# A change to a kernel

A Trainium2 kernel in Tile for eight cores. Each change is traced through the code before it is run; then its result is given, and at the end why.

## The inputs

From the reference program:

~~~python
D_MODEL = 1024
BATCH = 1
SEQ = 512
DEPTH = 1
HEAD_DIM = 64
D_MIX = D_MODEL
D_MOBA = D_MIX // 2
D_RET = D_MIX - D_MOBA
N_HEADS_MOBA = D_MOBA // HEAD_DIM
N_HEADS_RET = D_RET // HEAD_DIM
N_PROJ = 3 * D_MOBA + 4 * D_RET
MOBA_BLOCK = 256
MOBA_TOPK = 3
Q_BLOCK = 128
RET_CHUNK = 256
REL_BUCKETS = 32
REL_MAX_DIST = 128
ROPE_BASE = 10000.0
D_FF = ((8 * D_MODEL // 3 + 255) // 256) * 256
CONV_WIDTH = 3
EPS = 1e-6
NEG = -1e30
kernel_name = 'hybrid_moba_retention_block'
_drawn_inputs = setup_float32
def setup_float32(seed: int = 0) -> dict:
    key = jax.random.key(0)
    ks = jax.random.split(key, 12)
    L = DEPTH
    def nrm(k, shape, scale):
        return jax.random.normal(k, shape, jnp.float32) * scale
    return {
        'x': nrm(ks[0], (BATCH, SEQ, D_MODEL), 1.0),
        'norm_mix_pre': 1.0 + nrm(ks[1], (L, D_MODEL), 0.05),
        'w_in': nrm(ks[2], (L, D_MODEL, N_PROJ), D_MODEL ** -0.5),
        'rel_bias': nrm(ks[3], (REL_BUCKETS, N_HEADS_MOBA), 0.5),
        'w_out': nrm(ks[4], (L, D_MIX, D_MODEL), D_MIX ** -0.5),
        'norm_mix_post': 1.0 + nrm(ks[5], (L, D_MODEL), 0.05),
        'norm_ffn_pre': 1.0 + nrm(ks[6], (L, D_MODEL), 0.05),
        'w_up': nrm(ks[7], (L, D_MODEL, 2 * D_FF), D_MODEL ** -0.5),
        'conv_w': nrm(ks[8], (L, CONV_WIDTH, 2 * D_FF), CONV_WIDTH ** -0.5),
        'conv_b': nrm(ks[9], (L, 2 * D_FF), 0.02),
        'w_down': nrm(ks[10], (L, D_FF, D_MODEL), D_FF ** -0.5),
        'norm_ffn_post': 1.0 + nrm(ks[11], (L, D_MODEL), 0.05),
    }
def setup_float32(seed=0):
    import zlib
    import numpy as np
    out = dict(_drawn_inputs(seed))
    spreads = {}
    factors = {'conv_b': 3.396}
    for name, (base, spread) in spreads.items():
        noise = np.random.default_rng([zlib.crc32(name.encode()), seed]).standard_normal(out[name].shape)
        drawn = base * np.exp(spread * noise) if base else spread * noise
        out[name] = __import__('jax').numpy.asarray(drawn.astype(out[name].dtype))
    for name, factor in factors.items():
        out[name] = (out[name] * factor).astype(out[name].dtype)
    return out
def setup_inputs():
    return {k: jnp.asarray(v).astype(jnp.bfloat16) for k, v in setup_float32(0).items()}
~~~

## The kernel

This version passes the check below.

~~~python
import math
import ml_dtypes
import numpy as np
import concourse.bass as bass
from concourse import mybir
A = mybir.AluOpType
F = mybir.ActivationFunctionType
AX = mybir.AxisListType
BF = mybir.dt.bfloat16
F32 = mybir.dt.float32
E = mybir.EngineType
GROUPS = [list(range(8))]
EPS = 1e-6
MT = (128, 128, 96)
def input_shard_spec():
    return {"rel_bias": (None, ("core_a", "core_b", "hbm"))}
def _consts():
    bf = ml_dtypes.bfloat16
    n = np.arange(512)
    nf = np.maximum(n, 1).astype(np.float32)
    large = 16 + (np.log(nf / np.float32(16)) / np.float32(math.log(8.0)) * np.float32(16)).astype(np.int32)
    bucket = np.where(n < 16, n, np.minimum(large, 31))
    onehot = np.zeros((33, 640), np.float32)
    for u in range(640):
        onehot[bucket[511 - u] if u <= 511 else 32, u] = 1.0
    inv = np.float32(10000.0) ** (-np.arange(0, 64, 2, dtype=np.float32) / np.float32(64))
    ang = np.arange(512, dtype=np.float32)[None, :] * inv[:, None].astype(np.float32)
    cos, sin = np.cos(ang).astype(np.float64), np.sin(ang).astype(np.float64)
    tab = np.zeros((8, 128, 1024))
    for h in range(8):
        lg = math.log(1.0 - 2.0 ** (-5.0 - h))
        qd = np.exp((n - 256) * lg)[None, :]
        kd = np.exp((256 - n) * lg)[None, :] / 8
        tab[h, :, :512] = np.concatenate([cos * qd, cos * qd, cos * kd, cos * kd], 0)
        tab[h, :, 512:] = np.concatenate([sin * qd, sin * qd, sin * kd, sin * kd], 0)
    rot = np.zeros((128, 128), np.float32)
    for b in (0, 64):
        for m in range(32):
            rot[b + m + 32, b + m] = -1.0
            rot[b + m, b + m + 32] = 1.0
    ident = np.eye(128, dtype=np.float32)
    flip = ident[::-1].copy()
    p = np.arange(128)
    mask = (p[None, :] >= p[:, None]).astype(np.float32)
    quad = (p[:, None] % 32 == p[None, :] % 32).astype(np.float32)
    sel = (np.arange(4)[:, None] == p[None, :] // 32).astype(np.float32)
    mats = np.concatenate([ident, flip, rot, mask], 1)
    return mats.astype(bf), onehot.astype(bf), tab.astype(bf), quad, sel.astype(bf)
def kernel(tc, ins, outs):
    nc = tc.nc
    out = outs[0]
    x = ins["x"][0]
    w_in, w_out, w_up, w_down = ins["w_in"][0], ins["w_out"][0], ins["w_up"][0], ins["w_down"][0]
    mats_np, onehot_np, tab_np, quad_np, sel_np = _consts()
    mats_d = nc.inline_tensor(mats_np, name="mats")
    onehot_d = nc.inline_tensor(onehot_np, name="onehot")
    tab_d = nc.inline_tensor(tab_np, name="tabs")
    quad_d = nc.inline_tensor(quad_np, name="quadm")
    sel_d = nc.inline_tensor(sel_np, name="selm")
    r_dram = nc.dram_tensor("r_scratch", [640], BF)
    pid = nc.sync.partition_id()
    pidg = nc.gpsimd.partition_id()
    with tc.sbuf_pool(name="sb", bufs=1) as sb, tc.psum_pool(name="pt", bufs=2) as ppt, tc.psum_pool(name="pm", bufs=6) as ppm:
        def S(shape, dt, name):
            return sb.tile(shape, dt, name=name)
        def MM():
            return ppm.tile([128, 512], F32, name="mm")
        def TP():
            return ppt.tile([128, 1024], BF, name="tp")
        def load(eng, dst, s):
            eng.dma_start(out=dst, in_=s)
        bulk = []
        def bulk_load(dst, s):
            d = nc.sync.dma_start(out=dst, in_=s)
            if len(bulk) >= 3:
                tc.add_manual_dep(d.ins, bulk[-3].ins.name, mybir.DependencyInfo(mybir.DependencyClass.Sync, mybir.DependencyReason.SCHED_ONLY))
            bulk.append(d)
        start = tc.manual_schedule(engines={E.PE, E.Activation, E.DVE, E.SP, E.Pool})
        start.__enter__()
        mats = S([128, 512], BF, "mats")
        nc.scalar.dma_start(out=mats[:], in_=mats_d[:])
        oneh = S([33, 640], BF, "oneh")
        nc.scalar.dma_start(out=oneh[:], in_=onehot_d[:])
        nc.scalar.preload_act_table_set("natural_log_exp_and_others")
        ident, flip, rot, cmask = (mats[:, 128 * i:128 * i + 128] for i in range(4))
        wz = S([128, 512], BF, "wz")
        nc.vector.memset(wz[:], 0.0)
        rb = S([33, 1], BF, "rb")
        nc.vector.memset(rb[:], -1e30)
        eps = S([128, 1], F32, "eps")
        nc.vector.memset(eps[:], EPS)
        prow = S([8, 128], BF, "prow")
        xs = []
        for i in range(4):
            t = S([128, 1024], BF, f"xs{i}")
            load(nc.sync, t[:], x[i * 128:(i + 1) * 128, :])
            xs.append(t)
            if i == 0:
                load(nc.sync, prow[:], ins["norm_mix_pre"][0].rearrange("(k p) -> k p", p=128))
            if i == 1:
                load(nc.sync, rb[0:32, :], ins["rel_bias"][:, :])
        win = S([128, 8, 7, 64], BF, "win")
        wiv = w_in.rearrange("(k p) (g c) -> p k g c", p=128, c=512)
        for k in range(8):
            load(nc.sync, win[:, k], wiv[:, k, :, bass.ds(pid * 64, 64)])
        tab = S([128, 1024], BF, "tab")
        load(nc.sync, tab[:], tab_d[:][bass.ds(pid, 1)].rearrange("o p f -> (o p) f"))
        hb = S([128, 512], BF, "hb")
        base = r_dram[:]
        hb_src = bass.AP(base.tensor, base.offset, [[1, 128], [1, 512]])
        def rsqrt(dst, src, tmp):
            nc.scalar.activation(tmp, src, F.Ln, bias=eps[:])
            nc.scalar.activation(dst, tmp, F.Exp, scale=-0.5)
        def warm(n, ps=None):
            ps = MM() if ps is None else ps
            for _ in range(n):
                nc.tensor.matmul(ps[:], lhsT=wz[:, 0:128], rhs=wz[:], start=True, stop=True)
        warm(6)
        pc = TP()
        nc.tensor.transpose(pc[:, 0:8], prow[:], ident[0:8, 0:8])
        gcol = S([128, 16], F32, "gcol")
        nc.vector.tensor_copy(out=gcol[:, 0:8], in_=pc[:, 0:8])
        gb = S([128, 8, 128], BF, "gb")
        nc.gpsimd.tensor_copy(out=gb[:], in_=gcol[:, 0:8].unsqueeze(2).to_broadcast([128, 8, 128]))
        quad = S([128, 128], F32, "quad")
        load(nc.gpsimd, quad[:], quad_d[:])
        sel = S([4, 128], BF, "sel")
        load(nc.gpsimd, sel[:], sel_d[:])
        gp = S([4, 2, 256], BF, "gp")
        load(nc.gpsimd, gp[:, 0], ins["norm_mix_post"][0].rearrange("(q c) -> q c", q=4))
        load(nc.gpsimd, gp[:, 1], ins["norm_ffn_post"][0].rearrange("(q c) -> q c", q=4))
        xres = S([128, 2, 256], BF, "xres")
        xv = x.rearrange("(h s) (q c) -> q s h c", h=2, q=4)
        for q in range(4):
            load(nc.gpsimd, xres[32 * q:32 * q + 32], xv[q][bass.ds(pidg * 32, 32)])
        prow2 = S([8, 128], BF, "prow2")
        load(nc.gpsimd, prow2[:], ins["norm_ffn_pre"][0].rearrange("(k p) -> k p", p=128))
        cwrow = S([4, 2, 352], BF, "cwrow")
        cwv = ins["conv_w"][0].rearrange("j (g n) -> j g n", g=2)
        cbv = ins["conv_b"].rearrange("j (g n) -> j g n", g=2)
        load(nc.gpsimd, cwrow[0:3], cwv[:, :, bass.ds(pidg * 352, 352)])
        load(nc.gpsimd, cwrow[3:4], cbv[:, :, bass.ds(pidg * 352, 352)])
        hT0 = S([128, 8, 512], BF, "hT0")
        ssq = S([128, 4], F32, "ssq")
        lnv = S([128, 4], F32, "lnv")
        rstd = S([128, 4], F32, "rstd")
        junk = S([128, 1024], BF, "junk")
        def norm_x(h):
            for i in (2 * h, 2 * h + 1):
                nc.scalar.activation(junk[:], xs[i][:], F.Square, scale=1.0 / 32, accum_out=ssq[:, i:i + 1])
            rsqrt(rstd[:, 2 * h:2 * h + 2], ssq[:, 2 * h:2 * h + 2], lnv[:, 2 * h:2 * h + 2])
            for i in (2 * h, 2 * h + 1):
                nc.vector.tensor_scalar(out=xs[i][:], in0=xs[i][:], scalar1=rstd[:, i:i + 1], scalar2=None, op0=A.mult)
        def trans_x(*tiles):
            for i in tiles:
                tp = TP()
                for k in range(8):
                    nc.tensor.transpose(tp[:, k * 128:(k + 1) * 128], xs[i][:, k * 128:(k + 1) * 128], ident)
                nc.vector.tensor_tensor(out=hT0[:, :, i * 128:(i + 1) * 128], in0=tp[:].rearrange("p (k s) -> p k s", k=8), in1=gb[:], op=A.mult)
        Tp = [None, None]
        VG = [None, None]
        def proj(h, ks):
            if Tp[h] is None:
                Tp[h], VG[h] = MM(), MM()
            hs_ = slice(256 * h, 256 * h + 256)
            for k in ks:
                st, sp = k == 0, k == 7
                nc.tensor.matmul(Tp[h][:, 256:512], lhsT=win[:, k, 3:5, :], rhs=hT0[:, k, hs_], start=st, stop=sp, skip_group_check=True)
                nc.tensor.matmul(Tp[h][:, 0:256], lhsT=win[:, k, 0:2, :], rhs=hT0[:, k, hs_], start=False, stop=sp, skip_group_check=True)
                for ii in range(2):
                    i = 2 * h + ii
                    lh = hT0[:, k, i * 128:(i + 1) * 128]
                    nc.tensor.matmul(VG[h][:, ii * 192:ii * 192 + 64], lhsT=lh, rhs=win[:, k, 2, :], start=st and ii == 0, stop=sp, skip_group_check=True)
                    nc.tensor.matmul(VG[h][:, ii * 192 + 64:ii * 192 + 192], lhsT=lh, rhs=win[:, k, 5:7, :], start=False, stop=sp, skip_group_check=True)
        qm, km = S([128, 512], BF, "qm"), S([128, 512], BF, "km")
        qr, kr = S([128, 512], BF, "qr"), S([128, 512], BF, "kr")
        for w in (qm, km, qr, kr):
            nc.gpsimd.memset(w[64:128, :], 0.0)
        vv = S([128, 4, 128], BF, "vv")
        mx, sm, ri = S([128, 4], F32, "mx"), S([128, 4], F32, "sm"), S([128, 4], F32, "ri")
        mv = S([128, 4], F32, "mv")
        lny, ry = S([128, 4], F32, "lny"), S([128, 4], F32, "ry")
        sil = S([128, 4, 64], F32, "sil")
        yn = S([128, 4, 64], BF, "yn")
        yR = [S([128, 8, 32], BF, f"yR{h}") for h in range(2)]
        a_mark = {}
        def scores(sp, c0, i, start):
            n = 128 * (i + 1)
            nc.tensor.matmul(sp[:, c0:c0 + n], lhsT=flip, rhs=hb[:, 512 - n:512], start=start, stop=False, skip_group_check=True)
            nc.tensor.matmul(sp[:, c0:c0 + n], lhsT=qm[:, i * 128:(i + 1) * 128], rhs=km[:, 0:n], start=False, stop=True, skip_group_check=True)
            return sp[:, c0:c0 + n]
        def transP(i, P, eng):
            n = 128 * (i + 1)
            tp = TP()
            for j in range(i + 1):
                a_mark[f"PT{i // 2}"] = nc.tensor.transpose(tp[:, j * 128:(j + 1) * 128], P[:, j * 128:(j + 1) * 128], ident)
            PT = S([128, n], BF, f"PT{i}")
            if eng == "a":
                nc.scalar.activation(PT[:], tp[:, 0:n], F.Copy)
            else:
                nc.vector.tensor_copy(out=PT[:], in_=tp[:, 0:n])
            return PT
        def attention(h):
            hs_ = slice(256 * h, 256 * h + 256)
            i0, i2 = 2 * h, slice(2 * h, 2 * h + 2)
            T, V = Tp[h], VG[h]
            V3 = V[:, 0:384].rearrange("p (i c) -> p i c", i=2)
            raw = S([128, 256], BF, f"raw{h}")
            nc.scalar.activation(raw[:], T[:, 256:512], F.Copy)
            nc.scalar.activation(qm[0:64, hs_], T[0:64, 0:256], F.Copy, scale=0.125)
            yield "raw"
            gc, e = S([128, 2, 64], F32, f"gc{h}"), S([128, 2, 64], F32, f"ge{h}")
            nc.vector.tensor_scalar(out=gc[:], in0=V3[:, :, 128:192], scalar1=-80.0, scalar2=None, op0=A.max)
            nc.scalar.activation(e[:], gc[:], F.Exp, scale=-1.0)
            nc.scalar.activation(e[:], e[:], F.Ln, bias=1.0)
            nc.scalar.activation(e[:], e[:], F.Exp, scale=-1.0)
            nc.gpsimd.tensor_tensor(out=sil[:, i2], in0=gc[:], in1=e[:], op=A.mult)
            yield "gate"
            m1, m2 = S([128, 256], BF, f"m1{h}"), S([128, 256], BF, f"m2{h}")
            nc.vector.tensor_tensor(out=m1[:], in0=raw[:], in1=tab[:, 256 * h:256 * h + 256], op=A.mult)
            sw = MM()
            nc.tensor.matmul(sw[:, 0:256], lhsT=rot, rhs=raw[:], start=True, stop=True)
            nc.vector.tensor_tensor(out=m2[:], in0=sw[:, 0:256], in1=tab[:, 512 + 256 * h:768 + 256 * h], op=A.mult)
            nc.vector.tensor_tensor(out=qr[0:64, hs_], in0=m1[0:64], in1=m2[0:64], op=A.add)
            nc.vector.tensor_tensor(out=kr[0:64, hs_], in0=m1[64:128], in1=m2[64:128], op=A.add)
            vs = S([128, 2], F32, f"vs{h}")
            nc.vector.tensor_reduce(out=vs[:], in_=V3[:, :, 64:128], axis=AX.X, op=A.add)
            nc.vector.tensor_copy(out=vv[:, i2, 0:64], in_=V3[:, :, 0:64])
            nc.vector.scalar_tensor_tensor(out=vv[:, i2, 64:128], in0=vs[:].unsqueeze(2).to_broadcast([128, 2, 64]), scalar=-1.0 / 64, in1=V3[:, :, 64:128], op0=A.mult, op1=A.add)
            nc.vector.tensor_copy(out=km[0:64, hs_], in_=T[64:128, 0:256])
            yield "rot"
            at = S([128, 4, 256], BF, f"at{h}")
            aps = [MM() for _ in range(h + 1)]
            for j in list(range(2 * h, 2 * h + 2)) + list(range(2 * h)):
                off = 128 if j == 2 * h + 1 else 0
                c0 = 256 * (j % 2) + off
                nc.tensor.matmul(aps[j // 2][:, c0:256 * (j % 2) + 256], lhsT=kr[:, j * 128:(j + 1) * 128], rhs=qr[:, 256 * h + off:256 * h + 256], start=j % 2 == 0, stop=True, skip_group_check=True)
            j = 2 * h
            nc.vector.tensor_tensor(out=at[:, j, 0:128], in0=aps[h][:, 0:128], in1=cmask, op=A.mult)
            nc.vector.tensor_tensor(out=at[:, j + 1, 128:256], in0=aps[h][:, 384:512], in1=cmask, op=A.mult)
            nc.scalar.activation(at[:, j, 128:256], aps[h][:, 128:256], F.Copy)
            if h:
                nc.scalar.activation(at[:, 0:2, :], aps[0][:].rearrange("p (j c) -> p j c", j=2), F.Copy)
            yield "A"
            s0t = MM()
            s0 = scores(s0t, 0, i0, True)
            s1 = scores(s0t, 128, i0 + 1, False) if h == 0 else scores(MM(), 0, i0 + 1, True)
            yield "S"
            nc.vector.tensor_reduce(out=mx[:, i0:i0 + 1], in_=s0, axis=AX.X, op=A.max, negate=True)
            nc.vector.tensor_reduce(out=mx[:, i0 + 1:i0 + 2], in_=s1, axis=AX.X, op=A.max, negate=True)
            yield "max"
            P0 = S([128, 128 * (i0 + 1)], BF, f"P{i0}")
            nc.scalar.activation(P0[:], s0, F.Exp, bias=mx[:, i0:i0 + 1], accum_out=sm[:, i0:i0 + 1])
            yield "P0"
            YO = MM()
            Yv = YO[:, 0:128].rearrange("p (i c) -> p i c", i=2)
            Ov = s0t[:, 384:512].rearrange("p (i c) -> p i c", i=2)
            for ii in range(2):
                i = 2 * h + ii
                for j in range(i + 1):
                    nc.tensor.matmul(Yv[:, ii], lhsT=at[:, j, ii * 128:ii * 128 + 128], rhs=vv[:, j, 64:128], start=ii == 0 and j == 0, stop=j == i, skip_group_check=True)
            for ii in range(2):
                nc.scalar.activation(yn[:, i0 + ii], Yv[:, ii], F.Square, scale=0.125, accum_out=mv[:, i0 + ii:i0 + ii + 1])
            yield "Y"
            P1 = S([128, 128 * (i0 + 2)], BF, f"P{i0 + 1}")
            nc.scalar.activation(P1[:], s1, F.Exp, bias=mx[:, i0 + 1:i0 + 2], accum_out=sm[:, i0 + 1:i0 + 2])
            yield "P1"
            rsqrt(ry[:, i2], mv[:, i2], lny[:, i2])
            yield "ry"
            PT0 = transP(i0, P0, "v")
            yield "T0"
            PT1 = transP(i0 + 1, P1, "v")
            yield "T1"
            ycat = S([128, 2, 128], BF, f"ycat{h}")
            for ii in range(2):
                nc.vector.scalar_tensor_tensor(out=ycat[:, ii, 64:128], in0=Yv[:, ii], scalar=ry[:, i0 + ii:i0 + ii + 1], in1=sil[:, i0 + ii], op0=A.mult, op1=A.mult)
            yield "yr"
            for ii, PT in ((0, PT0), (1, PT1)):
                i = 2 * h + ii
                for j in range(i + 1):
                    nc.tensor.matmul(Ov[:, ii], lhsT=PT[:, j * 128:(j + 1) * 128], rhs=vv[:, j, 0:64], start=ii == 0 and j == 0, stop=j == i, skip_group_check=True)
            nc.vector.reciprocal(out=ri[:, i2], in_=sm[:, i2])
            nc.vector.tensor_tensor(out=ycat[:, :, 0:64], in0=Ov, in1=ri[:, i2].unsqueeze(2).to_broadcast([128, 2, 64]), op=A.mult)
            yield "PV"
            yT = S([128, 8, 32], BF, f"yT{h}")
            tp = TP()
            for ii in range(2):
                nc.tensor.transpose(tp[:, ii * 128:(ii + 1) * 128], ycat[:, ii, :], ident)
            nc.vector.tensor_copy(out=yT[:].rearrange("p a b -> p (a b)"), in_=tp[:, 0:256])
            a2a(yR[h][:], yT[:])
            yield "send"
        n_coll = [0]
        def stream():
            n_coll[0] += 1
            return f"s{n_coll[0]}"
        def a2a(dst, src):
            with tc.collective(replica_groups=GROUPS, stream=stream(), shared_outs=[dst], sems=1) as cc:
                (r,) = cc.sems
                inc = cc.remote_dma_broadcast_einops(dst, src, remote_sem=r, rearrange="R p S f -> S p R f")
                cc.wait_inc(r, inc, acquire=[dst])
        def gather(dst, src):
            with tc.collective(replica_groups=GROUPS, stream=stream(), shared_outs=[dst], sems=1) as cc:
                (r,) = cc.sems
                inc = cc.remote_dma_broadcast_einops(dst, src, remote_sem=r, repeat="R p f -> S p R f")
                cc.wait_inc(r, inc, acquire=[dst])
        cw = S([128, 6, 4], F32, "cw")
        gpb = S([128, 2, 256], BF, "gpb")
        halo = S([128, 6, 2], F32, "halo")
        def params():
            pc2 = TP()
            nc.tensor.transpose(pc2[:, 32:40], prow2[:], ident[0:8, 0:8])
            nc.vector.tensor_copy(out=gcol[:, 8:16], in_=pc2[:, 32:40])
            for g in range(2):
                for t in range(3):
                    nc.tensor.transpose(pc2[0:MT[t], (g * 3 + t) * 4:(g * 3 + t) * 4 + 4], cwrow[:, g, 128 * t:128 * t + MT[t]], ident[0:4, 0:4])
            for g in range(2):
                nc.vector.tensor_copy(out=cw[:, g * 3:g * 3 + 2, :], in_=pc2[:, g * 12:g * 12 + 8].rearrange("p (t j) -> p t j", j=4))
                nc.vector.tensor_copy(out=cw[0:96, g * 3 + 2, :], in_=pc2[0:96, g * 12 + 8:g * 12 + 12])
            gpp = MM()
            nc.tensor.matmul(gpp[:], lhsT=sel[:], rhs=gp[:].rearrange("q a c -> q (a c)"), start=True, stop=True)
            nc.scalar.activation(gpb[:], gpp[:].rearrange("p (a c) -> p a c", a=2), F.Copy)
            nc.vector.memset(halo[:], 0.0)
        x2 = [S([128, 256], F32, f"x2{h}") for h in range(2)]
        hT = [S([128, 8, 256], BF, f"hT{h}") for h in range(2)]
        def sq(src, name):
            q = S([128, 1], F32, name + "q")
            j = S([128, 256], BF, name + "j")
            nc.scalar.activation(j[:], src, F.Square, scale=1.0 / 32, accum_out=q[:])
            return q
        def tot(q):
            pp = MM()
            nc.tensor.matmul(pp[:, 0:1], lhsT=quad[:], rhs=q[:], start=True, stop=True, skip_group_check=True)
            return pp
        def rs(pp, name):
            ln, r = S([128, 1], F32, name + "l"), S([128, 1], F32, name + "r")
            rsqrt(r[:], pp[:, 0:1], ln[:])
            return r
        def wout(h):
            z = MM()
            for k in range(8):
                for q in range(4):
                    nc.tensor.matmul(z[32 * q:32 * q + 32, 0:256], lhsT=yR[h][:, k, :], rhs=wo[:, k, 256 * q:256 * q + 256], start=k == 0, stop=k == 7, tile_position=(0, 32 * q))
            yield "z"
            zt = S([128, 256], F32, f"zt{h}")
            q1 = sq(z[:, 0:256], f"n1{h}")
            nc.vector.tensor_tensor(out=zt[:], in0=z[:, 0:256], in1=gpb[:, 0], op=A.mult)
            yield "n1s"
            p1 = tot(q1)
            yield "n1p"
            r1 = rs(p1, f"n1{h}")
            nc.vector.scalar_tensor_tensor(out=x2[h][:], in0=zt[:], scalar=r1[:], in1=xres[:, h], op0=A.mult, op1=A.add)
            yield "n1"
            q2 = sq(x2[h][:], f"n2{h}")
            yield "n2s"
            p2 = tot(q2)
            yield "n2p"
            r2 = rs(p2, f"n2{h}")
            hn = S([128, 256], BF, f"hn{h}")
            nc.vector.tensor_scalar(out=hn[:], in0=x2[h][:], scalar1=r2[:], scalar2=None, op0=A.mult)
            yield "n2"
            tp = TP()
            for c in range(2):
                nc.tensor.transpose(tp[:, c * 128:(c + 1) * 128], hn[:, c * 128:(c + 1) * 128], ident)
            hs = S([128, 8, 32], BF, f"hs{h}")
            nc.vector.tensor_tensor(
                out=hs[:].rearrange("p (q c) r -> p c q r", c=2),
                in0=tp[:, 0:256].rearrange("p (c q r) -> p c q r", c=2, q=4),
                in1=gcol[:, 8:16].rearrange("p (q c) -> p c q", c=2).unsqueeze(3).to_broadcast([128, 2, 4, 32]), op=A.mult)
            gather(hT[h][:], hs[:].rearrange("p k r -> p (k r)"))
            yield "hs"
        fs = [[None] * 3, [None] * 3]
        cv = {}
        def up(h, t, g):
            M = MT[t]
            ps = MM()
            hv = hT[h][:].rearrange("p R (k r) -> p R k r", k=8)
            for k in range(8):
                nc.tensor.matmul(ps[0:M, 2:258].rearrange("p (R r) -> p R r", R=8), lhsT=wup[:, k, g, 128 * t:128 * t + M], rhs=hv[:, :, k, :], start=k == 0, stop=k == 7)
            gi = g * 3 + t
            c = cw[0:M, gi, :]
            u = S([128, 256], F32, f"u{h}{t}{g}")
            nc.scalar.activation(ps[0:M, 0:2], halo[0:M, gi], F.Copy)
            nc.scalar.activation(u[0:M, :], ps[0:M, 2:258], F.Identity, bias=c[:, 3:4], scale=c[:, 2:3])
            if h == 0:
                nc.scalar.activation(halo[0:M, gi], ps[0:M, 256:258], F.Copy)
            nc.vector.scalar_tensor_tensor(out=u[0:M, :], in0=ps[0:M, 1:257], scalar=c[:, 1:2], in1=u[0:M, :], op0=A.mult, op1=A.add)
            uo = u if g == 0 else S([128, 256], BF, f"ub{h}{t}")
            nc.vector.scalar_tensor_tensor(out=uo[0:M, :], in0=ps[0:M, 0:256], scalar=c[:, 0:1], in1=u[0:M, :], op0=A.mult, op1=A.add)
            cv[h, t, g] = uo
        fT = {(h, t): S([128, 256], BF, f"f{h}{t}") for h in range(2) for t in range(3)}
        for h in range(2):
            nc.gpsimd.memset(fT[h, 2][MT[2]:128, :], 0.0)
        def act(h, t):
            M = MT[t]
            ga = S([128, 256], BF, f"ga{h}{t}")
            nc.scalar.activation(ga[0:M, :], cv[h, t, 0][0:M, :], F.Gelu_apprx_tanh)
            f = fT[h, t]
            nc.vector.tensor_tensor(out=f[0:M, :], in0=ga[0:M, :], in1=cv[h, t, 1][0:M, :], op=A.mult)
            fR = S([128, 8, 32], BF, f"fR{h}{t}")
            a2a(fR[:], f[:].rearrange("p (R r) -> p R r", R=8))
            fs[h][t] = fR
        def down(h, t, y2):
            for R in range(8):
                for q in range(4):
                    nc.tensor.matmul(y2[32 * q:32 * q + 32, 0:256], lhsT=fs[h][t][0:MT[t], R, :], rhs=wd[t][0:MT[t], R, 256 * q:256 * q + 256], start=t == 0 and R == 0, stop=t == 2 and R == 7, tile_position=(0, 32 * q))
        oR = [S([128, 8, 256], BF, f"oR{h}") for h in range(2)]
        f0o = [None, None]
        def finish(h, y2):
            q3 = sq(y2[:, 0:256], f"n3{h}")
            yt = S([128, 256], F32, f"yt{h}")
            nc.vector.tensor_tensor(out=yt[:], in0=y2[:, 0:256], in1=gpb[:, 1], op=A.mult)
            yield "s"
            r3 = rs(tot(q3), f"n3{h}")
            o = S([128, 256], BF, f"o{h}")
            nc.vector.scalar_tensor_tensor(out=o[:], in0=yt[:], scalar=r3[:], in1=x2[h][:], op0=A.mult, op1=A.add)
            f0o[h] = o
            yield "o"
        def store(h):
            ov = out[0].rearrange("(h R r) (q c) -> h q r R c", h=2, R=8, q=4)
            for q in range(4):
                eng = nc.sync if h == 0 or q % 2 == 0 else nc.scalar
                eng.dma_start(out=ov[h, q], in_=oR[h][32 * q:32 * q + 32])
        norm_x(0)
        warm(5)
        trans_x(0, 1)
        norm_x(1)
        rrow = S([1, 640], BF, "rrow")
        for c in range(2):
            rp = MM()
            nc.tensor.matmul(rp[0:1, 0:320], lhsT=rb[:], rhs=oneh[:, c * 320:(c + 1) * 320], start=True, stop=True)
            nc.scalar.activation(rrow[:, c * 320:(c + 1) * 320], rp[0:1, 0:320], F.Copy)
        nc.scalar.dma_start(out=r_dram[:].rearrange("(o n) -> o n", o=1), in_=rrow[:])
        nc.sync.dma_start(out=hb[:], in_=hb_src)
        wo = S([128, 8, 1024], BF, "wo")
        wov = w_out.rearrange("(h r p) d -> h p r d", p=64, h=2)
        for c in range(4):
            for h in range(2):
                load(nc.sync, wo[64 * h:64 * h + 64, 2 * c:2 * c + 2], wov[h][:, 2 * c:2 * c + 2])
        wup = S([128, 8, 2, 352], BF, "wup")
        wuv = w_up.rearrange("(k p) (g n) -> p k g n", p=128, g=2)
        for kk in range(4):
            for g in range(2):
                bulk_load(wup[:, 2 * kk:2 * kk + 2, g], wuv[:, 2 * kk:2 * kk + 2, g, bass.ds(pid * 352, 352)])
        wd = []
        for t in range(3):
            w = S([128, 8, 1024], BF, f"wd{t}")
            for R in range(8):
                bulk_load(w[0:MT[t], R], w_down[352 * R + 128 * t:352 * R + 128 * t + MT[t], :])
            wd.append(w)
        proj(0, range(0, 4))
        trans_x(2, 3)
        proj(0, range(4, 8))
        Tp[1], VG[1] = MM(), MM()
        start.__exit__(None, None, None)
        end = tc.manual_schedule(engines={E.PE, E.Activation, E.DVE, E.SP})
        end.__enter__()
        a0, a1 = attention(0), attention(1)
        w0, w1 = wout(0), wout(1)
        def go(g, *names):
            for n in names:
                got = next(g)
                assert got == n, (got, n)
        go(a0, "raw", "gate", "rot")
        proj(1, range(0, 3))
        go(a0, "A", "S", "max", "P0", "Y")
        proj(1, range(3, 5))
        go(a0, "P1", "ry", "T0")
        proj(1, range(5, 6))
        go(a0, "T1")
        proj(1, range(6, 7))
        go(a0, "yr", "PV")
        proj(1, range(7, 8))
        go(a0, "send")
        wt = MM()
        go(a1, "raw", "gate")
        warm(2, wt)
        params()
        go(a1, "rot")
        warm(2, wt)
        go(w0, "z")
        go(a1, "A", "S")
        go(w0, "n1s", "n1p")
        warm(3, wt)
        go(a1, "max")
        go(w0, "n1")
        go(a1, "P0")
        go(w0, "n2s", "n2p")
        go(a1, "Y")
        warm(2, wt)
        go(w0, "n2")
        go(a1, "P1")
        go(w0, "hs")
        go(a1, "ry", "T0", "T1", "yr")
        warm(2, wt)
        go(a1, "PV", "send")
        warm(6, wt)
        up(0, 0, 0)
        go(w1, "z", "n1s")
        up(0, 0, 1)
        go(w1, "n1p", "n1", "n2s")
        up(0, 1, 0)
        go(w1, "n2p", "n2")
        up(0, 1, 1)
        go(w1, "hs")
        nc.scalar.preload_act_table_set("gelu_apprx_tanh_and_others")
        act(0, 0)
        act(0, 1)
        for h, t in ((0, 2), (1, 0), (1, 1), (1, 2)):
            up(h, t, 0)
            up(h, t, 1)
            act(h, t)
        nc.scalar.preload_act_table_set("natural_log_exp_and_others")
        y0, y1 = MM(), MM()
        for t in range(3):
            down(0, t, y0)
        f0, f1 = finish(0, y0), finish(1, y1)
        go(f0, "s")
        down(1, 0, y1)
        go(f0, "o")
        gather(oR[0][:], f0o[0][:])
        store(0)
        down(1, 1, y1)
        down(1, 2, y1)
        go(f1, "s", "o")
        gather(oR[1][:], f0o[1][:])
        store(1)
        end.__exit__(None, None, None)
~~~

## The check

Each version is built for the chip and then run in the instruction-level simulator with its race detector on. The run must end, and the outputs must be finite and agree with the reference within bounds. A version can fail by a data race, a semaphore race, a deadlock, NaN or inf, wrong values, a read of memory that it has not written, or a refusal by the build. The simulator fills memory that was never written with NaN and refuses most reads of bytes that still belong to an earlier tile. Tile gives a tile its slot at its first write; tiles of one tag take their slots in the order in which the code first writes them, while other ready work may be reordered; a deadlock over slots is found when the kernel is built.

## Change 1, to the kernel above

~~~diff
--- before.py
+++ after.py
@@ -31,8 +31,11 @@
         lg = math.log(1.0 - 2.0 ** (-5.0 - h))
         qd = np.exp((n - 256) * lg)[None, :]
         kd = np.exp((256 - n) * lg)[None, :] / 8
-        tab[h, :, :512] = np.concatenate([cos * qd, cos * qd, cos * kd, cos * kd], 0)
-        tab[h, :, 512:] = np.concatenate([sin * qd, sin * qd, sin * kd, sin * kd], 0)
+        tc_ = np.concatenate([cos * qd, cos * qd, cos * kd, cos * kd], 0)
+        ts_ = np.concatenate([sin * qd, sin * qd, sin * kd, sin * kd], 0)
+        for b in range(2):
+            tab[h, :, 512 * b:512 * b + 256] = tc_[:, 256 * b:256 * b + 256]
+            tab[h, :, 512 * b + 256:512 * b + 512] = ts_[:, 256 * b:256 * b + 256]
     rot = np.zeros((128, 128), np.float32)
     for b in (0, 64):
         for m in range(32):
@@ -78,33 +81,32 @@
         start = tc.manual_schedule(engines={E.PE, E.Activation, E.DVE, E.SP, E.Pool})
         start.__enter__()
         mats = S([128, 512], BF, "mats")
-        nc.scalar.dma_start(out=mats[:], in_=mats_d[:])
         oneh = S([33, 640], BF, "oneh")
-        nc.scalar.dma_start(out=oneh[:], in_=onehot_d[:])
+        xs = [S([128, 1024], BF, f"xs{i}") for i in range(4)]
+        prow = S([8, 128], BF, "prow")
+        rb = S([33, 1], BF, "rb")
+        nc.scalar.dma_start(out=xs[1][:], in_=x[128:256, :])
         nc.scalar.preload_act_table_set("natural_log_exp_and_others")
         ident, flip, rot, cmask = (mats[:, 128 * i:128 * i + 128] for i in range(4))
         wz = S([128, 512], BF, "wz")
         nc.vector.memset(wz[:], 0.0)
-        rb = S([33, 1], BF, "rb")
         nc.vector.memset(rb[:], -1e30)
         eps = S([128, 1], F32, "eps")
         nc.vector.memset(eps[:], EPS)
-        prow = S([8, 128], BF, "prow")
-        xs = []
-        for i in range(4):
-            t = S([128, 1024], BF, f"xs{i}")
-            load(nc.sync, t[:], x[i * 128:(i + 1) * 128, :])
-            xs.append(t)
-            if i == 0:
-                load(nc.sync, prow[:], ins["norm_mix_pre"][0].rearrange("(k p) -> k p", p=128))
-            if i == 1:
-                load(nc.sync, rb[0:32, :], ins["rel_bias"][:, :])
+        load(nc.sync, xs[0][:], x[0:128, :])
+        load(nc.sync, mats[:], mats_d[:])
+        load(nc.gpsimd, prow[:], ins["norm_mix_pre"][0].rearrange("(k p) -> k p", p=128))
+        load(nc.gpsimd, rb[0:32, :], ins["rel_bias"][:, :])
+        load(nc.gpsimd, oneh[:], onehot_d[:])
         win = S([128, 8, 7, 64], BF, "win")
         wiv = w_in.rearrange("(k p) (g c) -> p k g c", p=128, c=512)
         for k in range(8):
             load(nc.sync, win[:, k], wiv[:, k, :, bass.ds(pid * 64, 64)])
-        tab = S([128, 1024], BF, "tab")
-        load(nc.sync, tab[:], tab_d[:][bass.ds(pid, 1)].rearrange("o p f -> (o p) f"))
+        tab = S([128, 2, 512], BF, "tab")
+        tabv = tab_d[:][bass.ds(pid, 1)].rearrange("o p (h f) -> (o p) h f", h=2)
+        load(nc.sync, tab[:, 0], tabv[:, 0])
+        for i in (2, 3):
+            load(nc.sync, xs[i][:], x[i * 128:(i + 1) * 128, :])
         hb = S([128, 512], BF, "hb")
         base = r_dram[:]
         hb_src = bass.AP(base.tensor, base.offset, [[1, 128], [1, 512]])
@@ -145,12 +147,12 @@
         lnv = S([128, 4], F32, "lnv")
         rstd = S([128, 4], F32, "rstd")
         junk = S([128, 1024], BF, "junk")
-        def norm_x(h):
-            for i in (2 * h, 2 * h + 1):
-                nc.scalar.activation(junk[:], xs[i][:], F.Square, scale=1.0 / 32, accum_out=ssq[:, i:i + 1])
+        def sqx(i):
+            nc.scalar.activation(junk[:], xs[i][:], F.Square, scale=1.0 / 32, accum_out=ssq[:, i:i + 1])
+        def rsx(h):
             rsqrt(rstd[:, 2 * h:2 * h + 2], ssq[:, 2 * h:2 * h + 2], lnv[:, 2 * h:2 * h + 2])
-            for i in (2 * h, 2 * h + 1):
-                nc.vector.tensor_scalar(out=xs[i][:], in0=xs[i][:], scalar1=rstd[:, i:i + 1], scalar2=None, op0=A.mult)
+        def scx(i):
+            nc.vector.tensor_scalar(out=xs[i][:], in0=xs[i][:], scalar1=rstd[:, i:i + 1], scalar2=None, op0=A.mult)
         def trans_x(*tiles):
             for i in tiles:
                 tp = TP()
@@ -217,10 +219,10 @@
             nc.gpsimd.tensor_tensor(out=sil[:, i2], in0=gc[:], in1=e[:], op=A.mult)
             yield "gate"
             m1, m2 = S([128, 256], BF, f"m1{h}"), S([128, 256], BF, f"m2{h}")
-            nc.vector.tensor_tensor(out=m1[:], in0=raw[:], in1=tab[:, 256 * h:256 * h + 256], op=A.mult)
+            nc.vector.tensor_tensor(out=m1[:], in0=raw[:], in1=tab[:, h, 0:256], op=A.mult)
             sw = MM()
             nc.tensor.matmul(sw[:, 0:256], lhsT=rot, rhs=raw[:], start=True, stop=True)
-            nc.vector.tensor_tensor(out=m2[:], in0=sw[:, 0:256], in1=tab[:, 512 + 256 * h:768 + 256 * h], op=A.mult)
+            nc.vector.tensor_tensor(out=m2[:], in0=sw[:, 0:256], in1=tab[:, h, 256:512], op=A.mult)
             nc.vector.tensor_tensor(out=qr[0:64, hs_], in0=m1[0:64], in1=m2[0:64], op=A.add)
             nc.vector.tensor_tensor(out=kr[0:64, hs_], in0=m1[64:128], in1=m2[64:128], op=A.add)
             vs = S([128, 2], F32, f"vs{h}")
@@ -420,17 +422,21 @@
             for q in range(4):
                 eng = nc.sync if h == 0 or q % 2 == 0 else nc.scalar
                 eng.dma_start(out=ov[h, q], in_=oR[h][32 * q:32 * q + 32])
-        norm_x(0)
-        warm(5)
-        trans_x(0, 1)
-        norm_x(1)
         rrow = S([1, 640], BF, "rrow")
         for c in range(2):
             rp = MM()
             nc.tensor.matmul(rp[0:1, 0:320], lhsT=rb[:], rhs=oneh[:, c * 320:(c + 1) * 320], start=True, stop=True)
-            nc.scalar.activation(rrow[:, c * 320:(c + 1) * 320], rp[0:1, 0:320], F.Copy)
+            nc.vector.tensor_copy(out=rrow[:, c * 320:(c + 1) * 320], in_=rp[0:1, 0:320])
+        sqx(0)
+        sqx(1)
+        rsx(0)
+        scx(0)
+        scx(1)
         nc.scalar.dma_start(out=r_dram[:].rearrange("(o n) -> o n", o=1), in_=rrow[:])
+        warm(4)
+        trans_x(0, 1)
         nc.sync.dma_start(out=hb[:], in_=hb_src)
+        load(nc.sync, tab[:, 1], tabv[:, 1])
         wo = S([128, 8, 1024], BF, "wo")
         wov = w_out.rearrange("(h r p) d -> h p r d", p=64, h=2)
         for c in range(4):
@@ -447,9 +453,7 @@
             for R in range(8):
                 bulk_load(w[0:MT[t], R], w_down[352 * R + 128 * t:352 * R + 128 * t + MT[t], :])
             wd.append(w)
-        proj(0, range(0, 4))
-        trans_x(2, 3)
-        proj(0, range(4, 8))
+        proj(0, range(0, 8))
         Tp[1], VG[1] = MM(), MM()
         start.__exit__(None, None, None)
         end = tc.manual_schedule(engines={E.PE, E.Activation, E.DVE, E.SP})
@@ -461,39 +465,40 @@
                 got = next(g)
                 assert got == n, (got, n)
         go(a0, "raw", "gate", "rot")
-        proj(1, range(0, 3))
-        go(a0, "A", "S", "max", "P0", "Y")
-        proj(1, range(3, 5))
-        go(a0, "P1", "ry", "T0")
-        proj(1, range(5, 6))
-        go(a0, "T1")
-        proj(1, range(6, 7))
-        go(a0, "yr", "PV")
-        proj(1, range(7, 8))
+        sqx(2)
+        go(a0, "A")
+        sqx(3)
+        go(a0, "S", "max")
+        rsx(1)
+        go(a0, "P0")
+        scx(2)
+        scx(3)
+        go(a0, "Y", "P1", "ry", "T0")
+        trans_x(2)
+        go(a0, "T1", "yr")
+        trans_x(3)
+        go(a0, "PV")
+        proj(1, range(0, 2))
         go(a0, "send")
+        proj(1, range(2, 8))
         wt = MM()
         go(a1, "raw", "gate")
+        go(w0, "z", "n1s")
+        go(a1, "rot")
+        go(w0, "n1p", "n1")
         warm(2, wt)
         params()
-        go(a1, "rot")
+        go(a1, "A")
+        go(w0, "n2s", "n2p")
+        go(a1, "S")
+        go(w0, "n2")
+        go(a1, "max", "P0")
         warm(2, wt)
-        go(w0, "z")
-        go(a1, "A", "S")
-        go(w0, "n1s", "n1p")
-        warm(3, wt)
-        go(a1, "max")
-        go(w0, "n1")
-        go(a1, "P0")
-        go(w0, "n2s", "n2p")
-        go(a1, "Y")
-        warm(2, wt)
-        go(w0, "n2")
-        go(a1, "P1")
         go(w0, "hs")
-        go(a1, "ry", "T0", "T1", "yr")
+        go(a1, "Y", "P1", "ry", "T0", "T1", "yr")
         warm(2, wt)
         go(a1, "PV", "send")
-        warm(6, wt)
+        warm(2, wt)
         up(0, 0, 0)
         go(w1, "z", "n1s")
         up(0, 0, 1)
~~~

### Trace

1. The diff, hunk by hunk.
- Hunk 1 lays out `tab` per half: 256 cos columns, then 256 sin columns.
- Hunk 2 reorders loads. `mats` goes to sync; `prow`, `rb` and `oneh` go to gpsimd; `xs[1]` goes to scalar; `tab` becomes [128, 2, 512], loaded in two parts.
- Hunk 3 splits `norm_x` into `sqx`, `rsx` and `scx`.
- Hunk 4 changes the `tab` indices for `m1` and `m2`.
- Hunk 5 moves `rrow` ahead of the norm, evacuates it on the vector engine, and moves the second half of `tab`.
- Hunk 6 issues `proj(0, range(0, 8))` in one go.
- Hunk 7 reorders the end phase: `sqx(2)` to `trans_x(3)` inside `a0`, `proj(1)` late, `w0` earlier, and `params()` moved. It touches the tags `mm` (6 slots) and `tp` (2 slots), and the tiles `gpb`, `cw`, `gcol` and `halo`.

2. Do the table and its readers agree? For b=0, columns 0:256 are cos of positions 0..255 and 256:512 are sin of the same. For b=1, columns 512:768 and 768:1024 hold positions 256..511. `tabv` splits the free axis with h=2, f=512, so `tab[:, h, 0:256]` is cos and `tab[:, h, 256:512]` is sin. The shapes [128, 256] match `raw`. Values are unchanged.

3. Does each moved load come before its reader? `rb` is first filled by `nc.vector.memset(rb[:], -1e30)`, then rows 0:32 by the gpsimd load; the overlap is traced in that order, so row 32 keeps -1e30. `prow` and `mats` are written above `nc.tensor.transpose(pc[:, 0:8], prow[:], ...)`. `oneh` is loaded above the `rp` matmuls. `xs[0]` and `xs[1]` are loaded above `sqx(0)`, and `xs[2]` and `xs[3]` are loaded in the start phase. `tab[:, 1]` is loaded in the start phase, and its reader is `a1`'s "rot". None lacks a writer.

4. Is the new evacuation of `rrow` legal? `nc.vector.tensor_copy(out=rrow[...], in_=rp[0:1, 0:320])` reads fp32 PSUM and writes bf16 SBUF. The Trainium skill's PSUM page lets VectorE read any dtype there. Its 4-byte rule concerns writes to PSUM, which this is not. The DRAM round trip still stands as a write to `r_dram`, then `nc.sync.dma_start(out=hb[:], in_=hb_src)`, in that textual order.

5. Is the second half of the norm complete before use? `sqx(2)` and `sqx(3)` write `ssq[:, 2:4]`, `rsx(1)` writes `rstd[:, 2:4]`, `scx(2)` and `scx(3)` scale, and `trans_x(2)` and `trans_x(3)` write `hT0[:, :, 256:512]`. `proj(1, range(0, 2))` follows both. `proj(0)` reads only columns 0:256, written by `trans_x(0, 1)`. The order closes this. `k == 0` still opens each group, and the later ranges 2..7 add to it.

6. Can the `mm` slots cycle? At `proj(1, range(0, 2))` the live tiles are `Tp[1]`, `VG[1]` and perhaps `s0t` and `YO` of `a0`; "PV" was already issued, so the last two drain. Four at most. Next comes `z` of `w0`, whose last readers are in "n1s", then `sw` and `p1`. With `Tp[1]` and `VG[1]` that is at most five.

7. After that, `wt` is first written by `warm(2, wt)`, then `gpp`, two `aps`, `p2`, `s0t`, `s1` and `YO`. `Tp[1]` and `VG[1]` have their last readers in "rot", before `wt`. With `wt`, `s0t`, `s1` and `YO` held, four slots are busy, and the earlier tiles' readers precede them on their engines. In the `tp` pool each tile is read by a vector copy or product issued directly after its transposes. No slot cycle appears.

8. What does `params()` write, and where is it now? It writes `gcol[:, 8:16]`, `cw`, `halo`, and `nc.scalar.activation(gpb[:], gpp[:]..., F.Copy)`. The new end order is: `go(a1, "raw", "gate")`, `go(w0, "z", "n1s")`, `go(a1, "rot")`, `go(w0, "n1p", "n1")`, `warm(2, wt)`, `params()`.

9. Do the readers of these four come later? `gcol[:, 8:16]` is read in `w0`'s last section, run by `go(w0, "hs")`, after `params()`. `cw` and `halo` are read in `up(0, 0, 0)`, later still. These three close.

10. Does `gpb` close as well? The resumption that yields "n1s" runs `nc.vector.tensor_tensor(out=zt[:], in0=z[:, 0:256], in1=gpb[:, 0], op=A.mult)`. Before it, the only mention of `gpb` is `gpb = S([128, 2, 256], BF, "gpb")`, which allocates a name and writes nothing. No load or memset targets it; the gpsimd loads fill `gp`, a different tile. The sole writer is the activation in `params()`, two `go` calls further on.

11. Could tracing still order the write first? Dependencies follow the code's order, so the later write sees the earlier read as a write-after-read and must come behind it. The vector and scalar engines are also in the manual schedule `end`, which fixes each engine's own order, and with that write-after-read between them reordering offers no rescue. Since a tile takes its slot at its first write, `gpb` has no slot when "n1s" reads it. Whatever address it were given, nothing has filled it.

12. Is the effect confined? `zt[0]` feeds `x2[0]` in "n1", then the norm, the gather and the residual output. `w1`'s "n1s" runs after `params()` and reads good data. The first half is lost, but the read itself comes first.

13. Weighing. The tables, load moves, late norm, PSUM slots and `tp` rotation hold by steps 2 to 7. The moved `params()` leaves a certain read of unwritten `gpb` on every schedule. NaN would be the downstream effect if the read were let through; the refusal of the read is met earlier. The forecast is a failure by a read of memory never written, at `in1=gpb[:, 0]` in `wout(0)`.

Verdict before the run: it reads memory that it has not written, or goes out of bounds (chance of passing: 3 in 100).

### Result

The version read memory that it had not written, or went out of bounds.

~~~text
concourse.bass_interp.WorkerFailure: Worker process crashed during simulation: 1 (exit code 1), 3 (exit code 1), 4 (exit code 1), 5 (exit code 1), 6 (exit code 1), 7 (exit code 1), 8 (exit code 1)
Worker 1 raised RuntimeError: Attempt to read data for sbuf tensor gpb_198 (id: 48) accessed memory that's uninitialized
(The other workers' errors are in this exception's `raised`, and on stderr.)
~~~

## Trying a fix

Step 10 found this fault: worker 1's refused SBUF tensor `gpb_198` (id 48) is the `gpb` of that step. The other listed workers' texts are not printed. The repair must run `params()` before `w0`'s "n1s"; moving that call alone keeps the early `w0`.

~~~diff
--- before.py
+++ after.py
@@ -484,9 +484,9 @@
         wt = MM()
         go(a1, "raw", "gate")
+        params()
         go(w0, "z", "n1s")
         go(a1, "rot")
         go(w0, "n1p", "n1")
         warm(2, wt)
-        params()
         go(a1, "A")
         go(w0, "n2s", "n2p")
~~~

`gpb` is now filled before `zt` reads it, and `cw`, `halo` and `gcol` are filled earlier too. At the new place only `Tp[1]` and `VG[1]` must stay live in `mm`, so `gpp` makes three of six. `pc2` follows `tp` tiles whose readers were all issued earlier, and the inputs come from start-phase loads. The remaining risk is a second fault in the reordered schedule that the early crash hid. Chance of passing: 88 in 100.

The patched version passed the check.

The pass shows that the refused read is gone and that the check meets no second fault with `params()` at its earlier place; the patched version was not run on a chip. The patch gives up the later place of `params()`, whose work now stands ahead of `w0`'s "z" and "n1". A call between `go(w0, "z")` and `go(w0, "n1s")` would also supply the write; that was not run.

## Why change 1 failed

The deciding rule is that a vector instruction's read of an SBUF tile never written, as here, is refused; it comes from the check's text and the message. Tile derives its dependencies from code order, so a writer placed behind its reader gives the read nothing to wait for. Before the change, `params()` ran ahead of `go(w0, "z")` and `go(w0, "n1s", "n1p")`.

The result on a chip would be at risk as well (not run): by the code, whatever bytes were left there would scale `zt` and reach `x2[0]`, and so the output.

The trace in hindsight. The forecast was right. Steps 8 to 11 decided it, above all step 10; what they say of the order of reader and writer holds. Step 12 is wrong to leave the harm at the first half: `up(0, t, g)` copies the last two columns of that half into `halo`, and `up(1, t, g)` puts them in front of the second half, whose first two positions would be harmed too. One clause, step 11's "`gpb` has no slot when "n1s" reads it", rests only on the check's sentence that a tile takes its slot at its first write. The message shows a named SBUF tensor being read, and says nothing of slots; the finding does not need the clause. The patched version's pass bears out that the `mm` and `tp` rotation of steps 6 and 7 holds with `params()` moved earlier; for the failing order, that the simulator was reached shows only that the build found no slot deadlock.

To carry over. When a change reorders generator sections around a helper that fills shared tiles, list every tile the helper writes and find the first section that reads each one, and see that a write of the bytes it reads comes before it in the code, since Tile takes its dependencies from the code order.
